# A change to a kernel

A Trainium2 kernel in raw Bass. Each change is traced through the code before it is run; then its result is given, and at the end why.

## The inputs

From the reference program:

~~~python
D_MODEL = 2048
BATCH = 1
SEQ = 256
DEPTH = 1
HEAD_DIM = 128
HEADS = 4
GROUP_W = HEADS * HEAD_DIM
D_MIX = 4 * GROUP_W
N_SOFTMAX_HEADS = 2 * HEADS
MLSTM_CHUNK = 64
MLSTM_CONV = 4
MOBA_BLOCK = 256
MOBA_TOPK = 3
MOBA_QC = 16
RET_CHUNK = 128
NSA_CMP_LEN = 32
NSA_CMP_STRIDE = 16
NSA_SEL_BLOCK = 64
NSA_SEL_TOPN = 4
NSA_WINDOW = 512
NSA_QC = 32
WIN_QBLOCK = 128
N_GROUPS = 4
EXPERTS_PER_GROUP = 8
N_EXPERTS = N_GROUPS * EXPERTS_PER_GROUP
TOP_K_IN_GROUP = 2
D_EXPERT = 512
MOE_BLOCK = 128
NORM_EPS = 1e-6
NEG = -1e30
BIG = 1e9
D_IN = sum(w for _, w in IN_LAYOUT)
kernel_name = 'hybrid_mlstm_moba_retnet_nsa_hmoe'
_drawn_inputs = setup_inputs
def setup_inputs(seed: int = 0) -> dict:
    key = jax.random.key(seed)
    keys = iter(jax.random.split(key, 40))
    def nrm(shape, scale):
        return jax.random.normal(next(keys), shape, jnp.float32) * scale
    L, D, H, DH = DEPTH, D_MODEL, HEADS, HEAD_DIM
    f_bias = jnp.linspace(3.0, 6.0, H, dtype=jnp.float32)[None, :] + nrm((L, H), 0.1)
    return {
        'x': nrm((BATCH, SEQ, D), 1.0),
        'c': nrm((BATCH, D), 1.0),
        'norm1_g': 1.0 + nrm((L, D), 0.02),
        'norm2_g': 1.0 + nrm((L, D), 0.02),
        'ada_w': nrm((L, D, 6 * D), 0.5 * D ** -0.5),
        'ada_b': nrm((L, 6 * D), 0.01),
        'w_in': nrm((L, D, D_IN), D ** -0.5),
        'mlstm_gate_b': jnp.stack([nrm((L, H), 0.1), f_bias], axis=1),
        'mlstm_conv_w': nrm((L, MLSTM_CONV, 2 * GROUP_W), MLSTM_CONV ** -0.5),
        'mlstm_out_g': 1.0 + nrm((L, DH), 0.02),
        'moba_qk_g': 1.0 + nrm((L, 2, DH), 0.02),
        'ret_out_g': 1.0 + nrm((L, DH), 0.02),
        'nsa_q_g': 1.0 + nrm((L, DH), 0.02),
        'nsa_k_g': 1.0 + nrm((L, 3, DH), 0.02),
        'nsa_cmp_pos': nrm((L, 2, NSA_CMP_LEN, DH), 0.02),
        'nsa_cmp_w1': nrm((L, 2, NSA_CMP_LEN * DH, DH), (NSA_CMP_LEN * DH) ** -0.5),
        'nsa_cmp_w2': nrm((L, 2, DH, DH), DH ** -0.5),
        'w_out': nrm((L, D_MIX, D), D_MIX ** -0.5),
        'router_g_w': nrm((L, D, N_GROUPS), D ** -0.5),
        'router_g_b': nrm((L, N_GROUPS), 0.01),
        'router_e_w': nrm((L, D, N_EXPERTS), D ** -0.5),
        'router_e_b': nrm((L, N_EXPERTS), 0.01),
        'exp_w1': nrm((L, N_EXPERTS, D, D_EXPERT), D ** -0.5),
        'exp_w3': nrm((L, N_EXPERTS, D, D_EXPERT), D ** -0.5),
        'exp_w2': nrm((L, N_EXPERTS, D_EXPERT, D), D_EXPERT ** -0.5),
    }
def setup_inputs(seed=0):
    import zlib
    import numpy as np
    out = dict(_drawn_inputs(seed))
    spreads = {}
    factors = {'norm1_g': 7.024,
     'norm2_g': 5.386,
     'ada_b': 5.35,
     'mlstm_out_g': 8.0,
     'moba_qk_g': 8.0,
     'ret_out_g': 8.0,
     'nsa_q_g': 8.0,
     'nsa_k_g': 8.0,
     'nsa_cmp_pos': 8.0,
     'router_g_b': 8.0,
     'router_e_b': 8.0}
    for name, (base, spread) in spreads.items():
        noise = np.random.default_rng([zlib.crc32(name.encode()), seed]).standard_normal(out[name].shape)
        drawn = base * np.exp(spread * noise) if base else spread * noise
        out[name] = jnp.asarray(drawn.astype(out[name].dtype))
    for name, factor in factors.items():
        out[name] = (out[name] * factor).astype(out[name].dtype)
    return out
~~~

## The kernel

This version passes the check below. Parts that the changes do not touch are left out, as marked.

~~~python
from contextlib import ExitStack
import numpy as np
import concourse.bass as bass
from concourse import mybir
F32 = mybir.dt.float32
I32 = mybir.dt.int32
ALU = mybir.AluOpType
ACT = mybir.ActivationFunctionType
AX = mybir.AxisListType.X
P = 128
D = 2048
T = 256
TT = T // P
KT = D // P
H = 4
DH = 128
GW = H * DH
NE = 32
NG = 4
EPG = NE // NG
DE = 512
N_CMP = T // 16 - 1
CMP_LEN = 32
EPS = 1e-6
NEG = -1e30
QSCALE = float(DH) ** -0.5
LAYOUT = (('m_q', GW), ('m_k', GW), ('m_v', GW), ('m_o', GW), ('m_i', H), ('m_f', H),
# ... lines 28 to 30 left out
COL = {}
# ... lines 32 to 35 left out
NX = 2 * H + 3 * H
N_COLS = 88 + 64 + 64 + 2
CONST = {}
# ... lines 39 to 44 left out
NCONST = _o
N_FIRST = CONST['alibi'][0]
N_EARLY = CONST['decay'][0]
N_PAIRED = 8
ADA_LATER = [16, 12, 17, 13, 18, 14, 19, 15, 8, 9, 10, 11, 20, 21, 22, 23]
N_ADA = N_PAIRED + len(ADA_LATER)
ADA_LAST = N_ADA - 1
N_SUMMED = N_ADA - 4
EARLY_COLS = 2 * 3 * GW
EARLY = ('n_kc', 'n_vc', 'n_q')
ORDER = [('extras', 0), ('blocks', 0), ('ada', 8),
         ('chunk', 'n_ks'), ('gates', 0), ('cmp_hid', 0), ('norm', 'n_q'), ('ada', 9),
         ('chunk', 'n_vs'), ('cmp_out', 0), ('turn', 'n_q'), ('norm', 'n_ks'), ('ada', 10),
         ('chunk', 'n_kw'), ('cmp_kT', 0), ('cmp_scores', 0), ('turn', 'n_ks'), ('ada', 11),
         ('chunk', 'n_vw'), ('cmp_pT', 0), ('cmp_pv', 0), ('scores', 'slc'), ('norm', 'n_kw'), ('ada', 12),
         ('chunk', 'm_q'), ('turn', 'n_kw'), ('turn_p', 'slc'), ('ada', 13), ('conv', 'm_q'),
         ('chunk', 'm_k'), ('pv', 'slc'), ('ada', 14), ('conv', 'm_k'),
         ('chunk', 'm_v'), ('scores', 'win'), ('ada', 15),
         ('chunk', 'm_o'), ('turn_p', 'win'), ('pv', 'win'), ('ada', 16),
         ('chunk', 'b_v'), ('m_decay', 0), ('ada', 17),
         ('chunk', 'r_v'), ('turn_y', 'n'), ('m_scores', 0), ('ada', 18),
         ('chunk', 'b_q'), ('ada', 19), ('m_pv', 0), ('norm', 'b_q'),
         ('chunk', 'b_k'), ('ada', 20), ('turn', 'b_q'), ('turn_y', 'm'), ('norm', 'b_k'),
         ('chunk', 'r_q'), ('ada', 21), ('turn', 'b_k'), ('scores', 'moba'),
         ('chunk', 'r_k'), ('ada', 22), ('turn_p', 'moba'),
         ('chunk', 'r_g'), ('pv', 'moba'), ('r_scores', 0), ('turn_y', 'b'), ('r_pv', 0), ('turn_y', 'r')]
def place_sums(order):
    placed, waiting = [], []
    for step, arg in order:
        placed.append((step, arg))
        if step == 'ada':
            waiting.append(arg)
        elif step == 'chunk':
            placed += [('ada_sum', n) for n in waiting if n < N_SUMMED]
            waiting = []
    assert not waiting
    return placed
ORDER = place_sums(ORDER)
CHUNKS = list(EARLY) + [a for s, a in ORDER if s == 'chunk']
NORMS = [a for s, a in ORDER if s == 'norm']
MIXED = 'nmbr'
MIX_Y = {'m': 0, 'b': 1, 'r': 2, 'n': 3}
def part_of(n):
    return ADA_LATER[n - N_PAIRED] // 4, ADA_LATER[n - N_PAIRED] % 4
def weight_stream():
    items = []
    for n in range(N_PAIRED):
        items += [('ada', n, 0), ('ada', n, 1)]
    for step, arg in ORDER:
        if step in ('chunk', 'ada', 'cmp_hid'):
            items += [('cmp' if step == 'cmp_hid' else step, arg, 0), ('cmp' if step == 'cmp_hid' else step, arg, 1)]
    for n in range(D // 512):
        items += [('wout', n, 0), ('wout', n, 1)]
        if n == 0:
            items += [('ada', ADA_LAST, 0), ('ada', ADA_LAST, 1)]
    return items
STREAM = weight_stream()
RING = 5
HALF = 8 * 512
PER_GROUP = 24
EXPERT_BASE = len(STREAM)
def by_vector(item):
    return item[0] == 'ada' and (item[1] >= N_PAIRED or item[2] == 0)
def halves_used(i):
    v = sum(by_vector(STREAM[j]) for j in range(i))
    return i - v, v
FIRST_FILLS = [len(range(i, EXPERT_BASE, RING)) for i in range(RING)]
SLOT_OF = [*range(9), *range(8), *range(6), 8]
EXPERT_SLOTS = 9
PE_BASE = halves_used(EXPERT_BASE)[0]
SEMAPHORES = (
# ... lines 116 to 134 left out
def constants():
    c = np.zeros((P, NCONST), np.float32)
    def put(name, a):
        o, w = CONST[name]
        c[:, o:o + w] = np.asarray(a, np.float32).reshape(P, w)
# ... lines 140 to 145 left out
    put('iota', np.tile(np.arange(1, 33), (P, 1)))
# ... lines 147 to 160 left out
def build_program(nc, a, out):
    with ExitStack() as ctx:
        def sb(name, cols, dt=F32):
            return ctx.enter_context(nc.sbuf_tensor(name, [P, cols], dt))
        def psum(name, cols):
            return ctx.enter_context(nc.psum_tensor(name, [P, cols], F32))
# ... lines 167 to 175 left out
        PPY = sb("PPY", HALF)
        PA, PB, yb = PPY[:, 0:1536], PPY[:, 1536:3072], PPY[:, 3072:4096]
# ... lines 178 to 198 left out
        W = psum("W", 2048)
        M = psum("M", 1536)
        A = psum("A", 512)
# ... lines 202 to 204 left out
        YT = buf_x[:].rearrange("p (k t) -> p k t", k=KT)
        negmask = Z[:, 5120:5376]
        def const(name):
            o, w = CONST[name]
            return consts[:, o:o + w]
# ... lines 210 to 212 left out
        def slot(i):
            return Z[:, i * 1024:(i + 1) * 1024]
# ... lines 215 to 222 left out
        def heads(ap):
            return ap.rearrange("p (h t) -> p h t", h=H)
        def tth(ap):
            return ap.rearrange("p (a d) -> p a d", d=DH)
        CA_C, CA_N1, CA_N2, CA_CONV, CA_G = 0, 16, 32, 48, 80
        GAIN = {'m': CA_G, 'b_q': CA_G + 1, 'b_k': CA_G + 2, 'r': CA_G + 3, 'n_q': CA_G + 4,
                'cmp': CA_G + 5, 'n_ks': CA_G + 6, 'n_kw': CA_G + 7}
        used = [0]
        def sm(n):
            o = used[0]
            used[0] += n
            assert used[0] <= 512
            return small[:, o:o + n]
# ... lines 236 to 251 left out
        sem = {name: ctx.enter_context(nc.semaphore(name)) for name in SEMAPHORES}
        slot_full = [sem[f"slot_full{s}"] for s in range(RING)]
        half_used = sem["half_used"]
        def chunk_no(name):
            return CHUNKS.index(name) + 1
        def item_done(eng, kind, arg):
            if arg in EARLY:
                eng.wait_ge(sem["early_used"], N_PAIRED)
            else:
                eng.wait_ge(half_used, halves_used(STREAM.index((kind, arg, 1)) + 1)[0])
        def chunk_psum(name):
            n = CHUNKS.index(name)
            if n == 2:
                return M[:, 0:1024]
            o = 1024 * ((n if n < 2 else n - 1) % 2)
            return W[:, o:o + 1024]
        def kview(ap):
            return ap.rearrange("(k p) n -> p k n", p=P)
        h2T = Z[:, 0:4096].rearrange("p (k t) -> p k t", k=KT)
        XT = g1b[:].rearrange("p (k j) -> p k j", k=KT)
# ... lines 272 to 274 left out
        GT = tmp[:, 512:768]
# ... lines 276 to 288 left out
        def expert_arrives(eng, it, j):
            place, full, before = expert_ring[SLOT_OF[j]]
            eng.wait_ge(full, 16 * SLOT_OF.count(SLOT_OF[j]) * it + 16 * (before + SLOT_OF[:j + 1].count(SLOT_OF[j])))
            return place
        def halves_since(j):
            return next(d for d in range(1, PER_GROUP + 1) if SLOT_OF[(j - d) % PER_GROUP] == SLOT_OF[j])
        def load_rounds(eng):
            eng.wait_ge(sem["rounds_ready"], 1)
            return eng.value_load(cnt_i[0:1, 0:1], min_val=1, max_val=T // 32)
        block = ctx.enter_context(nc.Block())
        @block.sync
        def _(sp):
            def early_rows(n):
                if n >= 2:
                    sp.wait_ge(sem["early_used"], n - 1)
                sp.dma_start(early[n % 2], a['early'][n]).then_inc(sem[f"early_full{n % 2}"], 16)
# ... lines 305 to 317 left out
            def expert_half(g, j):
                q, part, hf = j // 6, j % 6 // 2, j % 2
                place, full, _ = expert_ring[SLOT_OF[j]]
                w = a[('exp_w1', 'exp_w3', 'exp_w2')[part]]
                sp.dma_start(place, w[4 * g + q, hf]).then_inc(full, 16)
            for j in range(PER_GROUP):
                if j == 0:
                    sp.wait_ge(sem["y_ready"], MIXED.index("r") + 1)
                elif j == 2:
                    sp.wait_ge(sem["y_turned"], MIXED.index("r") + 1)
                elif 3 <= j < 8:
                    sp.wait_ge(half_used, PE_BASE - RING + j - 2)
# ... lines 330 to 346 left out
        def _(pool):
            pool.memset(minus_half, -0.5).then_inc(sem["exponent_ready"], 1)
            pool.wait_ge(sem["exponent_ready"], 1)
            def rsqrt(v):
                return pool.tensor_tensor(v, v, minus_half[0:v.shape[0], 0:v.shape[1]], ALU.pow)
# ... lines 352 to 361 left out
            for step, arg in ORDER:
# ... lines 363 to 365 left out
                elif step == 'norm':
                    pool.wait_ge(sem["norm_ms"], NORMS.index(arg) + 1)
                    rsqrt(rst).then_inc(sem["norm_rstd"], 1)
                elif step in ('m_pv', 'r_pv'):
# ... lines 370 to 397 left out
        def _(pe):
            half = [0]
            def half_arrives():
                i = half[0]
                pe.wait_ge(slot_full[i % RING], 16 * (i // RING + 1))
                return ring[i % RING]
            def half_done(ins):
                ins.then_inc(half_used, 1)
                half[0] += 1
            def turn_x():
                for b in range(4):
                    if b == 0:
                        pe.wait_ge(sem["xhat_ready1"], 2)
                    if b >= 2:
                        pe.wait_ge(sem["xT_copied1"], b - 1)
                    for k in range(4):
                        for tt in range(TT):
                            o = (b % 2) * 1024 + k * T + tt * P
                            ins = pe.transpose(W[:, o:o + P], xs[:, tt, (4 * b + k) * P:(4 * b + k + 1) * P], ident)
                    ins.then_inc(sem["xT_turned1"], 1)
            def ada_products(n):
                if n == 0:
                    pe.wait_ge(sem["csil_ready"], 1)
                else:
                    pe.wait_ge(sem["ada_combined"], n)
                half[0] += 1
                w = half_arrives()
                for k in range(8):
                    j = k % 4
                    ins = pe.matmul(A[32 * j:32 * j + 32, :], csil[:, 32 * k:32 * k + 32],
                                    w[:, 512 * k:512 * k + 512], start=(k < 4), stop=(k >= 4))
                half_done(ins)
            def ada_combine(n):
                if n < N_PAIRED:
                    pe.wait_ge(sem["ada_added"], n + 1)
                else:
                    pe.wait_ge(sem["ada_half_used"], N_PAIRED + 2 * (n - N_PAIRED + 1))
                    pe.wait_ge(sem["ada_combined"], n)
                part = ada_s[n % 2]
                if n >= N_PAIRED and part_of(n)[0] == 2:
                    pe.matmul(A[:], ones, part[:], start=True, stop=True).then_inc(sem["ada_summed"], 1)
                else:
                    for b in range(4):
                        ins = pe.matmul(A[:, b:b + 1], part[:, b * P:(b + 1) * P], ones[:, 0:1], start=True, stop=True)
                    ins.then_inc(sem["ada_summed"], 1)
            def early_turned(name, n, w, first):
                dst = chunk_psum(name)
                for h in range(H):
                    for k in range(2):
                        kk = 2 * n + k
                        ins = pe.matmul(dst[:, h * T:h * T + T], w[:, first + 512 * k + h * P:first + 512 * k + h * P + P],
                                        hT[:, kk, :], start=(kk == 0 and h % 2 == 0), stop=(kk == KT - 1),
                                        skip_group_check=True)
                return ins
            def early_plain(name, n, k, w, first):
                dst = chunk_psum(name)
                for tt in range(TT):
                    kk = 2 * n + k
                    ins = pe.matmul(dst[:, tt * 512:tt * 512 + 512], hT[:, kk, tt * P:tt * P + P],
                                    w[:, first + 512 * k:first + 512 * k + 512], start=(kk == 0), stop=(kk == KT - 1))
                return ins
            def chunk_half(name, hf):
                n = CHUNKS.index(name)
                if hf == 0:
                    pe.wait_ge(sem["chunk_copied"], {3: 1, 4: 2}.get(n, n - 1))
                dst = chunk_psum(name)
                w = half_arrives()
                if name in ('m_q', 'm_k', 'r_q', 'r_k'):
                    for h in range(H):
                        for k in range(8):
                            kk = 8 * hf + k
                            ins = pe.matmul(dst[:, h * T:h * T + T],
                                            w[:, 512 * k + h * P:512 * k + h * P + P], hT[:, kk, :],
                                            start=(kk == 0 and h % 2 == 0), stop=(kk == KT - 1),
                                            skip_group_check=True)
                else:
                    for k in range(8):
                        for tt in range(TT):
                            kk = 8 * hf + k
                            ins = pe.matmul(dst[:, tt * 512:tt * 512 + 512], hT[:, kk, tt * P:tt * P + P],
                                            w[:, 512 * k:512 * k + 512], start=(kk == 0), stop=(kk == KT - 1))
                half_done(ins)
            def turn8(src):
                for h in range(H):
                    for tt in range(TT):
                        ins = pe.transpose(M[:, h * T + tt * P:h * T + tt * P + P],
                                           src[:, tt * 512 + h * DH:tt * 512 + h * DH + DH], ident)
                return ins
# ... lines 486 to 488 left out
            for n in range(N_PAIRED):
# ... lines 490 to 493 left out
                if n > 0:
                    early_plain('n_q', n - 1, 1, early[(n - 1) % 2], 2048).then_inc(sem["early_used"], 1)
                else:
                    pe.wait_ge(sem["xT_copied1"], 4)
                pe.wait_ge(sem[f"early_full{n % 2}"], 16 * (n // 2 + 1))
                pe.wait_ge(sem["h_ready"], n + 1)
                early_turned('n_kc', n, early[n % 2], 0)
                early_turned('n_vc', n, early[n % 2], 1024).then_inc(sem["early_turned"], 1)
            early_plain('n_q', N_PAIRED - 1, 0, early[1], 2048)
            early_plain('n_q', N_PAIRED - 1, 1, early[1], 2048).then_inc(sem["early_used"], 1)
            for step, arg in ORDER:
                if step == 'ada':
                    half[0] += 2
                elif step == 'ada_sum':
                    ada_combine(arg)
                elif step == 'chunk':
                    chunk_half(arg, 0)
                    chunk_half(arg, 1)
                elif step == 'extras':
                    pe.wait_ge(sem["misc_loaded"], 16 * 2)
                    for k in range(KT):
                        j = k % 4
                        ins = pe.matmul(M[32 * j:32 * j + 32, 1024:1024 + T], wx[:, 32 * k:32 * k + 32], hT[:, k, :],
                                        start=(k < 4), stop=(k >= KT - 4))
# ... lines 518 to 520 left out
                    pe.wait_ge(sem["chunk_copied"], 3)
# ... lines 522 to 577 left out
                elif step == 'turn':
# ... lines 579 to 589 left out
                    else:
                        pe.wait_ge(sem["yT_ready"], MIXED.index("m") + 1)
                    turn8(zslot[arg]).then_inc(sem["turned"], 1)
                elif step == 'scores':
                    n_att += 1
                    qn, kn = {'slc': ('n_q', 'n_ks'), 'win': ('n_q', 'n_kw'), 'moba': ('b_q', 'b_k')}[arg]
                    pe.wait_ge(sem["turned_ready"], {'slc': 2, 'win': 3, 'moba': 5}[arg])
                    if arg == 'slc':
                        pe.wait_ge(sem["cmp_y"], 1)
# ... lines 599 to 614 left out
                elif step == 'pv':
                    v = zslot[{'slc': 'n_vs', 'win': 'n_vw', 'moba': 'b_v'}[arg]]
                    pe.wait_ge(sem["chunk_copied"], chunk_no({'slc': 'n_vs', 'win': 'n_vw', 'moba': 'b_v'}[arg]))
                    pe.wait_ge(sem["pT_ready"], n_att)
                    for h in range(H):
# ... lines 620 to 639 left out
                elif step in ('m_scores', 'r_scores'):
# ... lines 641 to 643 left out
                    else:
                        pe.wait_ge(sem["chunk_copied"], chunk_no('r_k'))
                    if who == 'm':
                        pe.wait_ge(sem["yT_ready"], MIXED.index("n") + 1)
                    else:
                        pe.wait_ge(sem["y_ready"], MIXED.index("b") + 1)
                    qT, kT = heads(tslot[who + '_q']), heads(tslot[who + '_k'])
                    for h in range(H):
                        pe.matmul(M[:, h * T:h * T + T], kT[:, h, 0:P], qT[:, h, :], start=True, stop=True)
                        ins = pe.matmul(M[:, 1024 + h * P:1024 + h * P + P], kT[:, h, P:T], qT[:, h, P:T],
                                        start=True, stop=True)
                    ins.then_inc(sem[f"{who}_scores_done"], 1)
                elif step in ('m_pv', 'r_pv'):
                    who = step[0]
                    v = zslot[who + '_v']
                    pe.wait_ge(sem[f"{who}_p_ready"], 1)
                    pe.wait_ge(sem["chunk_copied"], chunk_no(who + '_v'))
                    if who == 'r':
                        pe.wait_ge(sem["yT_ready"], MIXED.index("b") + 1)
                    for h in range(H):
                        d = slice(h * DH, h * DH + DH)
                        o1 = M[:, 512 + h * DH:512 + h * DH + DH]
                        p0, p01, p11 = (PB[:, h * T:h * T + P], PB[:, h * T + P:h * T + T],
                                        PB[:, 1024 + h * P:1024 + h * P + P])
                        v0, v1 = v[:, d], v[:, 512 + h * DH:512 + h * DH + DH]
                        pe.matmul(M[:, d], p0, v0, start=True, stop=True)
                        pe.matmul(o1, p01, v0, start=True, stop=False)
                        ins = pe.matmul(o1, p11, v1, start=False, stop=True)
                        if who == 'm':
                            pe.matmul(M[:, 1024 + h:1025 + h], p0, ones[:, 0:1], start=True, stop=True)
                            pe.matmul(M[:, 1028 + h:1029 + h], p01, ones[:, 0:1], start=True, stop=False)
                            ins = pe.matmul(M[:, 1028 + h:1029 + h], p11, ones[:, 0:1], start=False, stop=True)
                    ins.then_inc(sem[f"{who}_pv_done"], 1)
                elif (step, arg) == ('turn_y', 'r'):
                    pass
                elif step == 'turn_y':
                    pe.wait_ge(sem["y_ready"], MIXED.index(arg) + 1)
                    if arg == 'n':
                        pe.wait_ge(sem["m_cols_read"], 1)
                        pe.wait_ge(sem["m_args_ready"], 1)
                    elif arg == 'm':
                        pe.wait_ge(sem["turned_ready"], 4)
                    elif arg == 'b':
                        pe.wait_ge(sem["r_p_ready"], 1)
                    turn8(yb).then_inc(sem["y_turned"], 1)
            def turn_x1(n, tiles):
                pe.wait_ge(sem["x1_ready"], n + 1)
                if tiles[0] % 4 == 0 and n > 0:
                    pe.wait_ge(sem["xT_copied2"], n)
                for k in tiles:
                    for tt in range(TT):
                        o = k % 4 * T + tt * P
                        ins = pe.transpose(M[:, o:o + P], x1[:, tt, k * P:k * P + P], ident)
                ins.then_inc(sem["xT_turned2"], 1)
            def router_wide(n):
                pe.wait_ge(sem["xT_copied2"], n + 1)
                if n == 0:
                    pe.wait_ge(sem["ada_combined"], N_SUMMED)
                    pe.wait_ge(sem["wr_ready"], 1)
                for k in range(4 * n, 4 * n + 4):
                    o = k % 2 * 64
                    ins = pe.matmul(A[o:o + 64, 0:T], wr[:, 64 * k:64 * k + 64], h2T[:, k, :],
                                    start=(k < 2), stop=(k >= 10))
                return ins
            def router_by_token(n, tiles):
                pe.wait_ge(sem["xT_copied2"], n + 1)
                for k in tiles:
                    for tt in range(TT):
                        ins = pe.matmul(M[:, 1024 + 64 * tt:1060 + 64 * tt], h2T[:, k, tt * P:tt * P + P],
                                        wr[:, 64 * k:64 * k + 36], start=False, stop=(k == KT - 1), skip_group_check=True)
                return ins
            for m in MIXED[0:3]:
                pe.wait_ge(sem["yT_ready"], MIXED.index(m) + 1)
            for n in range(D // 512):
                o = (n % 2) * 1024
                if n < 2:
                    pe.wait_ge(sem["chunk_copied"], len(CHUNKS) - 1 + n)
                else:
                    pe.wait_ge(sem["x1_ready"], n - 1)
                if n == 3:
                    w0 = half_arrives()
# ... lines 725 to 727 left out
                    for c in range(2):
# ... lines 729 to 735 left out
                        if c == 0:
                            ins.then_inc(sem["wout_part"], 1)
                            turn_x1(2, range(8, 12))
                            router_wide(1)
                        else:
                            ins.then_inc(half_used, 2)
                    continue
                for hf in range(2):
                    if (n, hf) == (0, 1):
                        pe.wait_ge(sem["y_ready"], MIXED.index("r") + 1)
                        turn8(yb).then_inc(sem["y_turned"], 1)
                        pe.wait_ge(sem["yT_ready"], MIXED.index("r") + 1)
                    w = half_arrives()
                    for k in range(8):
                        for tt in range(TT):
                            kk = 8 * hf + k
                            ins = pe.matmul(W[:, o + tt * 512:o + tt * 512 + 512], YT[:, kk, tt * P:tt * P + P],
                                            w[:, 512 * k:512 * k + 512], start=(kk == 0), stop=(kk == KT - 1))
                    half_done(ins)
                if n == 0:
                    half[0] += 2
                    pe.wait_ge(sem["shift_products"], 1)
                    pe.matmul(M[:, 1024:1060], ones, s36, start=True, stop=True).then_inc(sem["shift_logits"], 1)
                else:
                    turn_x1(n - 1, range(4 * n - 4, 4 * n))
                    if n > 1:
# ... lines 762 to 784 left out
            def gather():
                for b in range(2):
                    for k in range(8 * b, 8 * b + 8):
                        for tt in range(TT):
                            ins = pe.matmul(W[:, k * P:k * P + P], xs[:, tt, k * P:k * P + P],
                                            tmp[:, 128 * tt:128 * tt + 128], start=(tt == 0), stop=(tt == 1))
                    ins.then_inc(sem["gathered"], 1)
            def scatter(n):
                pe.wait_ge(sem["gt_ready"], n + 1)
                pe.wait_ge(sem["y_copied"], 16 * n + 16)
                for tt in range(TT):
                    if tt == 1:
                        pe.wait_ge(sem["y_added"], 2 * n + 1)
                    for b in range(4):
                        ins = pe.matmul(W[:, 512 * b:512 * b + 512], GT[:, tt * P:tt * P + P],
                                        ysb[:, 512 * b:512 * b + 512], start=True, stop=True)
                    ins.then_inc(sem["scattered"], 1)
# ... lines 802 to 807 left out
            with pe.Fori(0, rounds) as r:
                with pe.Fori(0, NE // 4) as g:
                    it = 8 * r + g
                    for q in range(4):
# ... lines 812 to 815 left out
                        for w13 in range(2):
                            for hf in range(2):
                                if (q, w13) == (0, 0):
                                    pe.wait_ge(sem["xt_act" if hf == 0 else "xt_dve"], it + 1)
                                w = expert_arrives(pe, it, 6 * q + 2 * w13 + hf)
                                for k in range(8):
# ... lines 822 to 857 left out
        def _(act):
# ... lines 859 to 880 left out
                act.activation(zslot[name], chunk_psum(name), ACT.Copy).then_inc(sem["chunk_copied"], 1)
            act.wait_ge(sem["gains_ready"], 1)
            n_turn = n_att = 0
            for step, arg in ORDER:
                if step == 'chunk':
# ... lines 886 to 900 left out
                    elif arg == 'r_g':
                        act.wait_ge(sem["y_ready"], MIXED.index("m") + 1)
                    if arg in ('m_q', 'm_k'):
                        dst, src = padv[:, int(arg == 'm_k'), :, 3:T + 3], heads(chunk_psum(arg))
                    else:
                        dst, src = zslot[arg], chunk_psum(arg)
                    act.activation(dst, src, ACT.Copy).then_inc(sem["chunk_copied"], 1)
                    if arg in ('m_o', 'r_g'):
                        act.wait_ge(sem["chunk_copied"], chunk_no(arg))
# ... lines 910 to 968 left out
                elif step == 'turn_y':
                    act.wait_ge(sem["y_turned"], MIXED.index(arg) + 1)
                    g = MIX_Y[arg]
                    kw = dict(scale=cols_a[:, GAIN[arg]:GAIN[arg] + 1]) if arg in 'mr' else {}
                    act.activation(buf_x[:, g * 1024:(g + 1) * 1024], M[:, 0:1024], ACT.Copy,
                            **kw).then_inc(sem["yT_ready"], 1)
            junk = (ada_s[0][:], gat[:, 0:512])
            def square_sums(n, d):
                act.wait_ge(sem["x1_ready"], n + 1)
                if n > 0:
                    act.wait_ge(sem["x1_squared"], n)
                for tt in range(TT):
                    ins = act.activation(junk[tt][:, 0:d.stop - d.start], x1[:, tt, d], ACT.Square,
                                         accum_out=ssp[:, 5 * tt + n:5 * tt + n + 1])
                ins.then_inc(sem["x1_squared"], 1)
            def keep_turned(n, k0, k1):
                act.wait_ge(sem["xT_turned2"], n + 1)
                o = k0 % 4 * T
                act.activation(Z[:, k0 * T:k1 * T], M[:, o:o + (k1 - k0) * T], ACT.Copy).then_inc(sem["xT_copied2"], 1)
# ... lines 988 to 1005 left out
            def dress_tokens():
                for k in range(8):
                    ins = act.activation(XT[:, k, :], W[:, k * P:k * P + P], ACT.Identity,
                                         scale=gsc[:, KT + k:KT + k + 1],
                                         bias=modc[:, 3 * KT + k:3 * KT + k + 1])
                ins.then_inc(sem["xt_act"], 1)
# ... lines 1012 to 1029 left out
        def _(dve):
            chain = [0]
            def step_no():
                chain[0] += 1
                return chain[0]
            def tt_op(o, x, y, op):
                return dve.tensor_tensor(o, x, y, op)
            def mean_eps(dst, src, n):
                return dve.tensor_scalar(dst, src, 1.0 / n, EPS, ALU.mult, ALU.add)
            def half_one_plus(v):
                dve.tensor_scalar(v, v, 0.5, 0.5, ALU.mult, ALU.add).then_inc(sem["dve_step"], 1)
                dve.wait_ge(sem["dve_step"], step_no())
            def bc(v, n):
                return v.unsqueeze(2).to_broadcast([v.shape[0], v.shape[1], n])
# ... lines 1044 to 1054 left out
            def ada_finish(n):
# ... lines 1056 to 1064 left out
                if part == 3:
# ... lines 1066 to 1069 left out
                    dve.wait_ge(sem["dve_step"], step_no())
            def ada_rows(n, hf, last):
                i = STREAM.index(('ada', n, hf))
                dve.wait_ge(slot_full[i % RING], 16 * (i // RING + 1))
# ... lines 1074 to 1112 left out
            def ada_accumulate(n):
                for hf in range(2):
                    ada_rows(n, hf, N_PAIRED + 2 * (n - N_PAIRED) + hf + 1)
            def out_norm(who, hs):
# ... lines 1117 to 1119 left out
                dve.wait_ge(sem["dve_step"], step_no())
                mean_eps(rsy, ssy, DH).then_inc(sem[f"y_{who}_ms"], 1)
                dve.wait_ge(sem[f"gate_tanh_{who}"], 1)
                gv = zslot['m_o'] if who == 'm' else PA[:, 0:1024]
                half_one_plus(gv)
                if who == 'r':
                    tt_op(gv, gv, zslot['r_g'], ALU.mult).then_inc(sem["dve_step"], 1)
                    dve.wait_ge(sem["dve_step"], step_no())
                dve.wait_ge(sem[f"y_{who}_rstd"], 1)
                tt_op(tth(hs), tth(hs), bc(rsy, DH), ALU.mult).then_inc(sem["dve_step"], 1)
                dve.wait_ge(sem["dve_step"], step_no())
                tt_op(yb, hs, gv, ALU.mult).then_inc(sem["y_ready"], 1)
            sgv = sgn[:].rearrange("p (a n) -> p a n", a=TT)
            n_att = 0
            for step, arg in ORDER:
                if step == 'ada':
                    ada_accumulate(arg)
                elif step == 'ada_sum':
# ... lines 1138 to 1173 left out
                        dve.wait_ge(sem["chunk_copied"], chunk_no(('n_kc', 'n_vc')[w]))
# ... lines 1175 to 1235 left out
                elif step == 'cmp_pv':
                    dve.wait_ge(sem["cmp_pv_done"], 1)
                    tt_op(tth(yb), tth(M[:, 0:1024]), bc(cf, DH), ALU.mult).then_inc(sem["cmp_y"], 1)
                elif step == 'norm':
                    z = zslot[arg]
                    dve.wait_ge(sem["chunk_copied"], chunk_no(arg))
# ... lines 1242 to 1245 left out
                    mean_eps(rst, ss, DH).then_inc(sem["norm_ms"], 1)
                    dve.wait_ge(sem["norm_rstd"], NORMS.index(arg) + 1)
                    tt_op(tth(z), tth(z), bc(rst, DH), ALU.mult).then_inc(sem["normed"], 1)
                elif step == 'scores':
# ... lines 1250 to 1263 left out
                elif step == 'pv':
# ... lines 1265 to 1267 left out
                    if arg != 'moba':
                        br = {'slc': 1, 'win': 2}[arg]
                        f2 = fac.rearrange("p (a h) -> p a h", a=TT)
                        tt_op(f2, f2, sgv[:, :, br * H:br * H + H], ALU.mult).then_inc(sem["dve_step"], 1)
                        dve.wait_ge(sem["dve_step"], step_no())
                    dve.wait_ge(sem["o_done"], n_att)
                    if arg == 'moba':
                        tt_op(tth(yb), tth(M[:, 0:1024]), bc(fac, DH), ALU.mult).then_inc(sem["y_ready"], 1)
                    else:
                        tt_op(tth(tmp[:, 0:1024]), tth(M[:, 0:1024]), bc(fac, DH),
# ... lines 1278 to 1280 left out
                        if arg == 'win':
                            ins.then_inc(sem["y_ready"], 1)
                            dve.tensor_copy(hsel[0:H, :].rearrange("p (h t) -> p h t", h=H),
                                            bc(ident[0:H, 0:H], P)).then_inc(sem["hsel_ready"], 1)
# ... lines 1285 to 1295 left out
                    dve.wait_ge(sem["chunk_copied"], chunk_no(arg))
# ... lines 1297 to 1346 left out
                elif step == 'r_scores':
# ... lines 1348 to 1350 left out
                    tt_op(heads(PB[:, 1024:1536]), heads(M[:, 1024:1536]), decay[:, :, 0:P],
                            ALU.mult).then_inc(sem["r_p_ready"], 1)
                elif step == 'r_pv':
                    dve.wait_ge(sem["r_pv_done"], 1)
                    hs = tmp[:, 1024:2048]
                    dve.tensor_copy(hs, M[:, 0:1024]).then_inc(sem["r_o_read"], 1)
                    dve.wait_ge(sem["r_o_read"], 1)
                    out_norm('r', hs)
            dve.wait_ge(sem["router_loaded"], 32)
            dve.wait_ge(sem["y_ready"], MIXED.index("r") + 1)
            wr3 = wr.rearrange("p (k n) -> p k n", k=KT)
            tt_op(tmp[:, 0:KT * 36].rearrange("p (k n) -> p k n", k=KT), wr3[:, :, 0:36],
# ... lines 1363 to 1368 left out
            dve.wait_ge(sem["shift_products"], 1)
            def residual(n, w_ap, d):
                if n > 0:
                    dve.wait_ge(sem["x1_ready"], n)
                width = d.stop - d.start
                t3 = tmp[:, 0:TT * width].rearrange("p (a d) -> p a d", a=TT)
                tt_op(t3, w_ap.rearrange("p (a d) -> p a d", a=TT), g1b[:, d].unsqueeze(1).to_broadcast([P, TT, width]),
                      ALU.mult).then_inc(sem["dve_step"], 1)
                dve.wait_ge(sem["dve_step"], step_no())
                tt_op(x1[:, :, d], x1[:, :, d], t3, ALU.add).then_inc(sem["x1_ready"], 1)
            for n in range(3):
                item_done(dve, 'wout', n)
                o = (n % 2) * 1024
                residual(n, W[:, o:o + 1024], slice(512 * n, 512 * n + 512))
                if n == 0:
                    dve.wait_ge(sem["shift_logits"], 1)
                    tt_op(rb[:], M[:, 1024:1060], rb[:], ALU.add).then_inc(sem["shift_read"], 1)
                    ada_accumulate(ADA_LAST)
            dve.tensor_scalar(jdesc, const('iota'), -1.0, 33.0, ALU.mult, ALU.add)
            dve.wait_ge(sem["wout_part"], 1)
            residual(3, W[:, 1024:1536], slice(1536, 1792))
            item_done(dve, 'wout', 3)
            residual(4, W[:, 1536:2048], slice(1792, 2048))
            dve.wait_ge(sem["x1_squared"], 5)
            dve.tensor_reduce(ssx, ssp.rearrange("p (a n) -> p a n", a=TT), AX, ALU.add).then_inc(sem["dve_step"], 1)
            dve.wait_ge(sem["dve_step"], step_no())
            mean_eps(rsx, ssx, D).then_inc(sem["x1_ms"], 1)
            L = lg.rearrange("p (a n) -> p a n", a=TT)
            Lg, Le = L[:, :, 0:NG], L[:, :, NG:36].rearrange("p a (g j) -> p a g j", g=NG)
# ... lines 1398 to 1442 left out
            def column(v, g):
                return v[:, :, bass.ds(4 * g, 4)].unsqueeze(3).to_broadcast([P, TT, 4, 32])
# ... lines 1445 to 1474 left out
            def dress_tokens():
                for k in range(8, KT):
                    ins = dve.tensor_scalar(XT[:, k, :], W[:, k * P:k * P + P], gsc[:, KT + k:KT + k + 1],
                                            modc[:, 3 * KT + k:3 * KT + k + 1], ALU.mult, ALU.add)
                ins.then_inc(sem["xt_dve"], 1)
# ... lines 1480 to 1489 left out
            def add_scattered(n):
                for tt in range(TT):
                    dve.wait_ge(sem["scattered"], 2 * n + tt + 1)
                    tt_op(x1[:, tt, :], W[:], x1[:, tt, :], ALU.add).then_inc(sem["y_added"], 1)
            rounds = load_rounds(dve)
            dve.wait_ge(sem["g2_ready"], 1)
            LINKS = 1 + 4
# ... lines 1497 to 1500 left out
                    def loop_step_no():
                        count[0] += 1
                        return LINKS * it + count[0]
# ... lines 1504 to 1526 left out
            for b in range(4):
# ... lines 1528 to 1530 left out
                dve.wait_ge(sem["scattered"], 16 * rounds + (2 * b + 2))
                tt_op(x1[:, 1, d], M[:, d] if b < 3 else A[:], x1[:, 1, d], ALU.add).then_inc(sem["out_ready"], 1)
AS_GIVEN = ('x', 'ada_b')
EXPERTS = ('exp_w1', 'exp_w3', 'exp_w2')
def rows_by_partition(w, n):
    return np.asarray(w).reshape(n, P, -1).transpose(1, 0, 2).reshape(P, -1)
def stream_half(inputs, kind, arg, hf):
    rows = slice(1024 * hf, 1024 * hf + 1024)
    if kind == 'ada' and arg < N_PAIRED:
        w = np.asarray(inputs['ada_w'][0, rows])
        return rows_by_partition(np.concatenate([w[:, D + 256 * arg:D + 256 * arg + 256],
                                                 w[:, 256 * arg:256 * arg + 256]], 1), 8)
    if kind == 'ada':
        o = 512 * ADA_LATER[arg - N_PAIRED]
        return rows_by_partition(inputs['ada_w'][0, rows, o:o + 512], 8)
    if kind == 'chunk':
        return rows_by_partition(inputs['w_in'][0, rows, COL[arg]:COL[arg] + GW], 8)
    if kind == 'cmp':
        return rows_by_partition(inputs['nsa_cmp_w1'][0, hf], CMP_LEN)
    return rows_by_partition(inputs['w_out'][0, rows, 512 * arg:512 * arg + 512], 8)
def early_rows_of(inputs, n):
    tiles = slice(256 * n, 256 * n + 256)
    return np.concatenate([rows_by_partition(inputs['w_in'][0, tiles, COL[c]:COL[c] + GW], 2) for c in EARLY], 1)
def columns(inputs):
    def by_column(v):
        return np.asarray(v, np.float32).reshape(-1, P).T
    ada_b = np.asarray(inputs['ada_b'][0]).reshape(6, D)
    out = [by_column(inputs[n]) for n in ('c', 'norm1_g', 'norm2_g', 'mlstm_conv_w', 'mlstm_out_g', 'moba_qk_g',
                                          'ret_out_g', 'nsa_q_g', 'nsa_k_g')]
    out += [by_column(ada_b[i]) for i in (1, 0, 4, 3)] + [by_column(inputs['nsa_cmp_pos'])]
    gate_b = np.zeros((P, 2), np.float32)
    gate_b[0:H] = np.asarray(inputs['mlstm_gate_b'][0]).T
    out = np.concatenate(out + [gate_b], 1)
    assert out.shape == (P, N_COLS)
    return np.ascontiguousarray(out)
def packed_experts(w):
    w = np.asarray(w)[0].reshape(NE, 2, -1, P, w.shape[-1])
    return np.ascontiguousarray(w.transpose(0, 1, 3, 2, 4)).reshape(NE, 2, P, HALF)
def kernel(**inputs):
# ... lines 1570 to 1593 left out
    aps = {n[3:]: nc.dram_tensor(n, v.shape, F32, kind="ExternalInput").ap() for n, v in arrays.items()}
    out = nc.dram_tensor("out", (1, T, D), F32, kind="ExternalOutput").ap()
# ... lines 1596 to 1598 left out
~~~

## The check

Each version is built for the chip and then run in the instruction-level simulator with its race detector on. The run must end, and the outputs must be finite and agree with the reference within bounds. A version can fail by a data race, a semaphore race, a deadlock, NaN or inf, wrong values, a read of memory that it has not written, or a refusal by the build. The simulator fills memory that was never written with NaN and refuses most reads of bytes that still belong to an earlier tile.

## Change 1, to the kernel above

~~~diff
--- before.py
+++ after.py
@@ -54,20 +54,23 @@
 EARLY = ('n_kc', 'n_vc', 'n_q')
 ORDER = [('extras', 0), ('blocks', 0), ('ada', 8),
          ('chunk', 'n_ks'), ('gates', 0), ('cmp_hid', 0), ('norm', 'n_q'), ('ada', 9),
-         ('chunk', 'n_vs'), ('cmp_out', 0), ('turn', 'n_q'), ('norm', 'n_ks'), ('ada', 10),
-         ('chunk', 'n_kw'), ('cmp_kT', 0), ('cmp_scores', 0), ('turn', 'n_ks'), ('ada', 11),
-         ('chunk', 'n_vw'), ('cmp_pT', 0), ('cmp_pv', 0), ('scores', 'slc'), ('norm', 'n_kw'), ('ada', 12),
-         ('chunk', 'm_q'), ('turn', 'n_kw'), ('turn_p', 'slc'), ('ada', 13), ('conv', 'm_q'),
-         ('chunk', 'm_k'), ('pv', 'slc'), ('ada', 14), ('conv', 'm_k'),
-         ('chunk', 'm_v'), ('scores', 'win'), ('ada', 15),
-         ('chunk', 'm_o'), ('turn_p', 'win'), ('pv', 'win'), ('ada', 16),
-         ('chunk', 'b_v'), ('m_decay', 0), ('ada', 17),
-         ('chunk', 'r_v'), ('turn_y', 'n'), ('m_scores', 0), ('ada', 18),
-         ('chunk', 'b_q'), ('ada', 19), ('m_pv', 0), ('norm', 'b_q'),
-         ('chunk', 'b_k'), ('ada', 20), ('turn', 'b_q'), ('turn_y', 'm'), ('norm', 'b_k'),
-         ('chunk', 'r_q'), ('ada', 21), ('turn', 'b_k'), ('scores', 'moba'),
-         ('chunk', 'r_k'), ('ada', 22), ('turn_p', 'moba'),
-         ('chunk', 'r_g'), ('pv', 'moba'), ('r_scores', 0), ('turn_y', 'b'), ('r_pv', 0), ('turn_y', 'r')]
+         ('chunk', 'n_vs'), ('cmp_out', 0), ('norm', 'n_ks'), ('ada', 10), ('turn', 'n_q'),
+         ('chunk', 'n_kw'), ('cmp_kT', 0), ('ada', 11), ('cmp_scores', 0),
+         ('chunk', 'n_vw'), ('turn', 'n_ks'), ('norm', 'n_kw'), ('ada', 12), ('cmp_pT', 0),
+         ('chunk', 'm_q'), ('cmp_pv', 0), ('ada', 13), ('scores', 'slc'), ('conv', 'm_q'),
+         ('chunk', 'm_k'), ('turn', 'n_kw'), ('ada', 14), ('turn_p', 'slc'), ('conv', 'm_k'),
+         ('chunk', 'm_v'), ('pv', 'slc'), ('ada', 15), ('scores', 'win'),
+         ('chunk', 'm_o'), ('turn_p', 'win'), ('ada', 16), ('pv', 'win'),
+         ('chunk', 'b_v'), ('m_decay', 0), ('ada', 17), ('turn_y', 'n'),
+         ('chunk', 'r_v'), ('m_scores', 0), ('ada', 18),
+         ('chunk', 'b_q'), ('norm', 'b_q'), ('m_pv', 0), ('ada', 19), ('turn', 'b_q'),
+         ('chunk', 'b_k'), ('turn_y', 'm'), ('norm', 'b_k'), ('ada', 20), ('turn', 'b_k'),
+         ('chunk', 'r_q'), ('scores', 'moba'), ('ada', 21), ('turn_p', 'moba'),
+         ('chunk', 'r_k'), ('pv', 'moba'), ('ada', 22), ('r_scores', 0),
+         ('chunk', 'r_g'), ('r_pv', 0), ('turn_y', 'b'), ('turn_y', 'r')]
+BETWEEN_HALVES = (('turn', 'n_q'), ('cmp_scores', 0), ('cmp_pT', 0), ('scores', 'slc'), ('turn_p', 'slc'),
+                  ('scores', 'win'), ('pv', 'win'), ('turn_y', 'n'), ('turn', 'b_q'), ('turn', 'b_k'),
+                  ('turn_p', 'moba'), ('r_scores', 0))
 def place_sums(order):
     placed, waiting = [], []
     for step, arg in order:
@@ -80,10 +83,23 @@
     assert not waiting
     return placed
 ORDER = place_sums(ORDER)
+def order_of_pe():
+    placed, waiting = [], []
+    for step, arg in ORDER:
+        if (step, arg) in BETWEEN_HALVES:
+            waiting.append((step, arg))
+        elif step == 'chunk':
+            placed += [('first_half', arg), *waiting, ('second_half', arg)]
+            waiting = []
+        else:
+            assert not waiting or step == 'conv'
+            placed.append((step, arg))
+    return placed
+PE_ORDER = order_of_pe()
 CHUNKS = list(EARLY) + [a for s, a in ORDER if s == 'chunk']
 NORMS = [a for s, a in ORDER if s == 'norm']
 MIXED = 'nmbr'
-MIX_Y = {'m': 0, 'b': 1, 'r': 2, 'n': 3}
+MIX_Y = {'m': 0, 'n': 1, 'b': 2, 'r': 3}
 def part_of(n):
     return ADA_LATER[n - N_PAIRED] // 4, ADA_LATER[n - N_PAIRED] % 4
 def weight_stream():
@@ -501,13 +517,14 @@
                 early_turned('n_vc', n, early[n % 2], 1024).then_inc(sem["early_turned"], 1)
             early_plain('n_q', N_PAIRED - 1, 0, early[1], 2048)
             early_plain('n_q', N_PAIRED - 1, 1, early[1], 2048).then_inc(sem["early_used"], 1)
-            for step, arg in ORDER:
+            for step, arg in PE_ORDER:
                 if step == 'ada':
                     half[0] += 2
                 elif step == 'ada_sum':
                     ada_combine(arg)
-                elif step == 'chunk':
+                elif step == 'first_half':
                     chunk_half(arg, 0)
+                elif step == 'second_half':
                     chunk_half(arg, 1)
                 elif step == 'extras':
                     pe.wait_ge(sem["misc_loaded"], 16 * 2)
@@ -658,8 +675,6 @@
                     v = zslot[who + '_v']
                     pe.wait_ge(sem[f"{who}_p_ready"], 1)
                     pe.wait_ge(sem["chunk_copied"], chunk_no(who + '_v'))
-                    if who == 'r':
-                        pe.wait_ge(sem["yT_ready"], MIXED.index("b") + 1)
                     for h in range(H):
                         d = slice(h * DH, h * DH + DH)
                         o1 = M[:, 512 + h * DH:512 + h * DH + DH]
@@ -674,7 +689,7 @@
                             pe.matmul(M[:, 1028 + h:1029 + h], p01, ones[:, 0:1], start=True, stop=False)
                             ins = pe.matmul(M[:, 1028 + h:1029 + h], p11, ones[:, 0:1], start=False, stop=True)
                     ins.then_inc(sem[f"{who}_pv_done"], 1)
-                elif (step, arg) == ('turn_y', 'r'):
+                elif step == 'turn_y' and arg in 'br':
                     pass
                 elif step == 'turn_y':
                     pe.wait_ge(sem["y_ready"], MIXED.index(arg) + 1)
@@ -683,8 +698,6 @@
                         pe.wait_ge(sem["m_args_ready"], 1)
                     elif arg == 'm':
                         pe.wait_ge(sem["turned_ready"], 4)
-                    elif arg == 'b':
-                        pe.wait_ge(sem["r_p_ready"], 1)
                     turn8(yb).then_inc(sem["y_turned"], 1)
             def turn_x1(n, tiles):
                 pe.wait_ge(sem["x1_ready"], n + 1)
@@ -712,10 +725,10 @@
                         ins = pe.matmul(M[:, 1024 + 64 * tt:1060 + 64 * tt], h2T[:, k, tt * P:tt * P + P],
                                         wr[:, 64 * k:64 * k + 36], start=False, stop=(k == KT - 1), skip_group_check=True)
                 return ins
-            for m in MIXED[0:3]:
+            for m in MIXED[0:2]:
                 pe.wait_ge(sem["yT_ready"], MIXED.index(m) + 1)
             for n in range(D // 512):
-                o = (n % 2) * 1024
+                o = (n + 1) % 2 * 1024
                 if n < 2:
                     pe.wait_ge(sem["chunk_copied"], len(CHUNKS) - 1 + n)
                 else:
@@ -743,10 +756,16 @@
                 for hf in range(2):
                     if (n, hf) == (0, 1):
                         pe.wait_ge(sem["y_ready"], MIXED.index("r") + 1)
+                        pe.wait_ge(sem["yT_ready"], MIXED.index("b") + 1)
                         turn8(yb).then_inc(sem["y_turned"], 1)
-                        pe.wait_ge(sem["yT_ready"], MIXED.index("r") + 1)
                     w = half_arrives()
                     for k in range(8):
+                        if (n, hf, k) == (0, 0, 4):
+                            pe.wait_ge(sem["y_ready"], MIXED.index("b") + 1)
+                            pe.wait_ge(sem["r_o_read"], 1)
+                            turn8(yb).then_inc(sem["y_turned"], 1)
+                        elif (n, hf, k) == (0, 1, 4):
+                            pe.wait_ge(sem["yT_ready"], MIXED.index("r") + 1)
                         for tt in range(TT):
                             kk = 8 * hf + k
                             ins = pe.matmul(W[:, o + tt * 512:o + tt * 512 + 512], YT[:, kk, tt * P:tt * P + P],
@@ -1128,6 +1147,8 @@
                 dve.wait_ge(sem[f"y_{who}_rstd"], 1)
                 tt_op(tth(hs), tth(hs), bc(rsy, DH), ALU.mult).then_inc(sem["dve_step"], 1)
                 dve.wait_ge(sem["dve_step"], step_no())
+                if who == 'r':
+                    dve.wait_ge(sem["y_turned"], MIXED.index("b") + 1)
                 tt_op(yb, hs, gv, ALU.mult).then_inc(sem["y_ready"], 1)
             sgv = sgn[:].rearrange("p (a n) -> p a n", a=TT)
             n_att = 0
@@ -1378,7 +1399,7 @@
                 tt_op(x1[:, :, d], x1[:, :, d], t3, ALU.add).then_inc(sem["x1_ready"], 1)
             for n in range(3):
                 item_done(dve, 'wout', n)
-                o = (n % 2) * 1024
+                o = (n + 1) % 2 * 1024
                 residual(n, W[:, o:o + 1024], slice(512 * n, 512 * n + 512))
                 if n == 0:
                     dve.wait_ge(sem["shift_logits"], 1)
@@ -1386,9 +1407,9 @@
                     ada_accumulate(ADA_LAST)
             dve.tensor_scalar(jdesc, const('iota'), -1.0, 33.0, ALU.mult, ALU.add)
             dve.wait_ge(sem["wout_part"], 1)
-            residual(3, W[:, 1024:1536], slice(1536, 1792))
+            residual(3, W[:, 0:512], slice(1536, 1792))
             item_done(dve, 'wout', 3)
-            residual(4, W[:, 1536:2048], slice(1792, 2048))
+            residual(4, W[:, 512:1024], slice(1792, 2048))
             dve.wait_ge(sem["x1_squared"], 5)
             dve.tensor_reduce(ssx, ssp.rearrange("p (a n) -> p a n", a=TT), AX, ALU.add).then_inc(sem["dve_step"], 1)
             dve.wait_ge(sem["dve_step"], step_no())
@@ -1547,7 +1568,9 @@
         return rows_by_partition(inputs['w_in'][0, rows, COL[arg]:COL[arg] + GW], 8)
     if kind == 'cmp':
         return rows_by_partition(inputs['nsa_cmp_w1'][0, hf], CMP_LEN)
-    return rows_by_partition(inputs['w_out'][0, rows, 512 * arg:512 * arg + 512], 8)
+    w = np.concatenate([inputs['w_out'][0, GW * i:GW * i + GW, 512 * arg:512 * arg + 512]
+                        for i in (('m', 'b', 'r', 'n').index(m) for m in MIX_Y)], 0)
+    return rows_by_partition(w[rows], 8)
 def early_rows_of(inputs, n):
     tiles = slice(256 * n, 256 * n + 256)
     return np.concatenate([rows_by_partition(inputs['w_in'][0, tiles, COL[c]:COL[c] + GW], 2) for c in EARLY], 1)
~~~

### Trace

1. Hunks in order.
- ORDER: steps are moved and BETWEEN_HALVES added. This touches M, the zslots, and the weight stream only if chunk, ada or cmp_hid order moves.
- `order_of_pe`: builds a list for PE only, splitting each chunk in two.
- MIX_Y: n 3→1, b 1→2, r 2→3, so `buf_x` column groups move.
- PE loop: `first_half`/`second_half`.
- `r_pv`: loses its wait on `yT_ready` 3. `turn_y` b becomes a pass, and its `r_p_ready` wait goes.
- wout: prologue waits only for n and m, W halves are swapped, turns of b and r sit inside n=0.
- out_norm: r waits `y_turned` 3.
- residuals: W offsets swapped.
- host: w_out rows permuted.

2. Does the assertion in `order_of_pe` hold? Each between-halves step must be followed only by a chunk, a conv or another between-halves step. `('scores','slc'), ('conv','m_q'), ('chunk','m_k')` passes, as does `('turn_p','slc'), ('conv','m_k')`. The others (turn n_q, cmp_scores, cmp_pT, scores win, pv win, turn_y n, turn b_q, turn b_k, turn_p moba, r_scores) stand directly before a chunk. `ada_sum` steps follow the chunk, after `waiting` is emptied. The list ends with nothing waiting.

3. Is the weight stream unchanged? Chunks still run n_ks, n_vs, n_kw, n_vw, m_q, m_k, m_v, m_o, b_v, r_v, b_q, b_k, r_q, r_k, r_g, with ada 8..22 between them and cmp_hid after n_ks. PE adds 2 to `half[0]` at each ada. No ada falls between two halves, so the ring indices agree.

4. Can the ring stop PE? In the steady part, first half of chunk k+1 at index i needs slot i-5, which is the second half of ada k-1. DVE uses that earlier in ORDER. The first half also waits for `chunk_copied` n-1, given by earlier copies. For r_g, n=17: the wait is 16, and r_k is copy 17, so nothing circular arises. The second half follows the inserted steps, whose partners lie before that chunk in ORDER. At this level no cycle forms.

5. Does an inserted M operation spoil the open W accumulation? `start` clears bits in its own bank only, as the Trainium skill's PSUM page says, and `turn8`, `m_scores` and `r_scores` write only M. The output regions of the hidden cmp steps are not shown. Matmuls complete in order, and the copy of a chunk follows its second half.

6. Relative order of M users on PE. Old and new both give turn n_q, cmp_kT, cmp_scores, turn n_ks, cmp_pT, cmp_pv, scores slc, turn n_kw, turn_p slc, pv slc, win, m_decay, turn_y n, m_scores, m_pv, turn b_q, turn_y m, turn b_k, moba, r_scores. Only r_pv against turn_y b swaps. Norms do move on DVE: n_kw now precedes scores slc, and b_q precedes m_pv. Could `turn` of n_kw or b_q have relied on `normed` to cover a DVE read of M? The chain ends in `else: pe.wait_ge(sem["yT_ready"], MIXED.index("m") + 1)`, a wait beside norm for b_k; the branches for the other turns are in lines 579 to 589, left out. This remains a risk.

7. r_pv writes M[0:1024] after `r_p_ready` 1. That is incremented by the DVE product from M[1024:1536]; the instructions for the lower columns are left out. `r_scores` waited `y_ready` 3, meaning the moba product has read M and written yb. The old `yT_ready` 3 wait guarded ACT's copy of turned b; that turn now comes later, so the guard has nothing to protect here.

8. Turn of b, at (0,0,4): waits `y_ready` 3 and `r_o_read` 1. The latter is `dve.tensor_copy(hs, M[:, 0:1024]).then_inc(sem["r_o_read"], 1)`, so M is free. It raises `y_turned` to 3. ACT copies M into YT, `yT_ready` 3. At (0,1) PE waits `y_ready` 4 and `yT_ready` 3, turns r, `y_turned` 4. At k=4 it waits `yT_ready` 4. Later, `turn_x1(0)` overwrites M[0:1024] after that.

9. Is there a cycle? DVE's final r product waits `y_turned` 3. PE reaches that turn with `r_o_read`, which DVE raises before out_norm, and with yT 2 and `chunk_copied` 17. ACT reaches `turn_y` b after its r_g copy. PE's (0,1) wait for `y_ready` 4 comes after the b turn. The chain ends. Pool's r_pv step is partly hidden but its order is unchanged against DVE.

10. yb is overwritten for r only by `tt_op(yb, hs, gv, ALU.mult)` in the printed text, after `y_turned` 3. Whether the first lines of out_norm (1117 to 1119) use yb as scratch is left out. Printed operands are hs in tmp and gv in PA, both apart from yb at 3072:4096.

11. Layout. YT tile kk = 4g+h. With m 0, n 1, b 2, r 3, the first half (kk 0..7) needs m and n, which `for m in MIXED[0:2]` covers. kk 8..11 is b (yT 3); kk 12..15 is r (yT 4). The host iterates MIX_Y as m, n, b, r, giving indices 0, 3, 1, 2 into w_out's m, b, r, n, then `w[rows]`. Rows match. ACT's m and r scales go by name. Whether `buf_x` columns 1024:2048 hold anything live at `turn_y` n lies in left-out declarations.

12. W halves. len(CHUNKS)=18. r_k is n=16: 1024*(15%2)=1024; r_g is n=17: offset 0. wout n=0 now uses 1024 after `chunk_copied` 17, which is r_k's copy. n=1 uses 0 after 18, r_g's copy. n=2 uses 1024 after `x1_ready` 1; n=3 uses 0 after 2. Residual reads 1024, 0, 1024, then 0:512 and 512:1024. Lines 729 to 735 for n=3 are left out; `o` is 0 there and the old residual offsets were o and o+512.

13. SP: expert j=0 waits `y_ready` 4, j=2 waits `y_turned` 4. y_ready 4 still follows r_pv, and y_turned 4 still follows the last yb read. The moved turns do not weaken them.

14. Moved later, past a chunk: turn n_ks past n_vw, cmp_pv and scores slc past m_q, turn n_kw and turn_p slc past m_k, pv slc past m_v. Slot guards in lines 886 to 900 are left out, so a guard against a later step cannot be excluded. turn_y n moves ahead of `ada_sum` 17; its waits `m_cols_read` and `m_args_ready` are raised in unseen lines.

15. Forecast. The printed lines close every new ordering: W halves, YT groups, yb reuse, M handover. The riskiest new access is the turn of b into M amid wout, closed by `pe.wait_ge(sem["r_o_read"], 1)`, with yb closed by the new `y_turned` wait. The remaining doubt is a race through moved norms or aliased buffers. A pass is expected.

Verdict before the run: it passes the check (chance of passing: 66 in 100).

### Result

The version passed the check. It also gave the right result on a Trainium2 chip.

## Why change 1 passed

A near version failed with a data race:

~~~text
PsumBankConflict: PSUM bank conflict (core 0): PE WRITE(W) and the earlier Activation READ(W) both use PSUM bank 0, partitions 0-31, and nothing orders them: the earlier instruction is Activation instruction #77 and engine PE is only synchronized with Activation instructions through #76.
Prior Instruction I-3172 : ACT Activation wait:S[y_ready]>=2 out=[dt.float32@Zpad_set+4096:[[12312, 128], [1, 1024]]] in=[dt.float32@W_set:[[2048, 128], [1, 1024]], 0, 1, 0] func=ActivationFunctionType.Copy  update:S[chunk_copied]++1
[cut]
~~~

From that version to this one:

~~~diff
--- before.py
+++ after.py
@@ -729,5 +729,5 @@
                 pe.wait_ge(sem["yT_ready"], MIXED.index(m) + 1)
             for n in range(D // 512):
-                o = (n % 2) * 1024
+                o = (n + 1) % 2 * 1024
                 if n < 2:
                     pe.wait_ge(sem["chunk_copied"], len(CHUNKS) - 1 + n)
@@ -1400,5 +1400,5 @@
             for n in range(3):
                 item_done(dve, 'wout', n)
-                o = (n % 2) * 1024
+                o = (n + 1) % 2 * 1024
                 residual(n, W[:, o:o + 1024], slice(512 * n, 512 * n + 512))
                 if n == 0:
@@ -1408,7 +1408,7 @@
             dve.tensor_scalar(jdesc, const('iota'), -1.0, 33.0, ALU.mult, ALU.add)
             dve.wait_ge(sem["wout_part"], 1)
-            residual(3, W[:, 1024:1536], slice(1536, 1792))
+            residual(3, W[:, 0:512], slice(1536, 1792))
             item_done(dve, 'wout', 3)
-            residual(4, W[:, 1536:2048], slice(1792, 2048))
+            residual(4, W[:, 512:1024], slice(1792, 2048))
             dve.wait_ge(sem["x1_squared"], 5)
             dve.tensor_reduce(ssx, ssp.rearrange("p (a n) -> p a n", a=TT), AX, ALU.add).then_inc(sem["dve_step"], 1)
~~~

The output projection now starts early: the prologue waits only for `MIXED[0:2]`. With 18 chunks, `chunk_psum` puts r_k (n=16) at W[1024:2048] and r_g (n=17) at W[0:1024]. The first projection waits for `chunk_copied` 17, which is r_k's copy, so only the upper half is free. `o = (n + 1) % 2 * 1024` gives exactly 1024 for n=0, and 0 for n=1 after `chunk_copied` 18.

The near version kept `o = (n % 2) * 1024`, so n=0 wrote W from column 0. The message names an Activation read of 1024 columns of W with `wait:S[y_ready]>=2` and `update:S[chunk_copied]`. This is the r_g copy, which waits `MIXED.index("m") + 1`. PE was synchronized only through Activation #76, and the copy is #77.

The original kernel used the same offset safely. PE waited for `yT_ready` 3, and Activation makes b's YT copy after its r_g copy in its in-order stream. The change removed that wait, both before r_pv and in the prologue.

The deciding rule comes from the message: two engines on one PSUM bank must be ordered. The Trainium skill's PSUM page says the same of real hardware by bank and quadrant. The residual offsets had to follow the swap; keeping them alone at the old values was not run.

The trace in hindsight. The forecast was right. Step 12 decided it: it matches W[1024:2048] to r_k's copy 17 and W[0:1024] to r_g's copy 18. It does not say that the removed `yT_ready` 3 wait made the swap necessary, and step 15 ranks the turn of b as riskier. Steps 6, 10, 11, 12 and 14 rested partly on left-out lines: guards of the other turns, the start of out_norm, what else lives in `buf_x`, the n=3 products, and the slot guards. The pass settles those doubts for the simulator's check, and the chip run shows a right result.

To carry over. When a change drops a wait to start PSUM writes earlier, check which engine's later reads that wait also covered, and match each bank written to the copy counted by the waits that remain.
